# A change to a kernel

A Trainium2 kernel in raw Bass. Each change is traced through the code before it is run; then its result is given, and at the end why.

## The inputs

From the reference program:

~~~python
D_MODEL = 2048
BATCH = 1
SEQ = 256
DEPTH = 1
MEM_LEN = 256
RWKV_HEADS = 16
RWKV_HEAD_DIM = 64
RWKV_WIDTH = RWKV_HEADS * RWKV_HEAD_DIM
ATT_Q_HEADS = 16
ATT_KV_HEADS = 4
ATT_HEAD_DIM = 64
ATT_WIDTH = ATT_Q_HEADS * ATT_HEAD_DIM
ATT_KV_WIDTH = ATT_KV_HEADS * ATT_HEAD_DIM
MIX_WIDTH = RWKV_WIDTH + ATT_WIDTH
WINDOW = 128
BLOCK = 128
DECAY_RANK = 96
ICLR_RANK = 96
VRES_RANK = 64
GATE_RANK = 256
GN_EPS = 64e-5
RWKV_COLS = 3 * RWKV_WIDTH + 2 * DECAY_RANK + 2 * ICLR_RANK + GATE_RANK
IN_COLS = RWKV_COLS + ATT_WIDTH + 2 * ATT_KV_WIDTH
N_BUCKETS = 32
MAX_DISTANCE = 128
XATT_HEADS = 4
XATT_HEAD_DIM = 128
XATT_WIDTH = XATT_HEADS * XATT_HEAD_DIM
N_GROUPS = 4
EXPERTS_PER_GROUP = 8
TOP_K = 2
D_EXPERT = 512
EPS = 1e-6
NEG_INF = -1e30
kernel_name = "hymba_rwkv7_swa_hmoe_encoder"
~~~

The reference program's inputs, by name, type and shape:

~~~text
x: float32 [1, 256, 2048]
mem: float32 [1, 256, 2048]
w_in: float32 [1, 2048, 5248]
shift_prev: float32 [1, 3712]
shift_next: float32 [1, 3712]
decay_w0: float32 [1, 2, 1024]
decay_w2: float32 [1, 2, 96, 1024]
iclr_a0: float32 [1, 2, 1024]
iclr_a2: float32 [1, 2, 96, 1024]
gate_w2: float32 [1, 256, 1024]
vres_v0: float32 [0, 1024]
vres_w1: float32 [0, 1024, 64]
vres_w2: float32 [0, 64, 1024]
k_k: float32 [1, 1024]
k_a: float32 [1, 1024]
r_k: float32 [1, 1024]
ln_x_gain: float32 [1, 1024]
ln_x_bias: float32 [1, 1024]
att_sink: float32 [1, 16]
att_out_gain: float32 [1, 1024]
rel_bias_table: float32 [32, 16]
w_out: float32 [1, 2048, 2048]
norm_mix: float32 [1, 2048]
norm_xatt: float32 [1, 2048]
mem_norm: float32 [1, 2048]
xatt_wq: float32 [1, 2048, 512]
xatt_wk: float32 [1, 2048, 512]
xatt_wv: float32 [1, 2048, 512]
xatt_wo: float32 [1, 512, 2048]
norm_moe: float32 [1, 2048]
router_coarse_w: float32 [1, 2048, 4]
router_coarse_b: float32 [1, 4]
router_fine_w: float32 [1, 2048, 32]
router_fine_b: float32 [1, 4, 8]
expert_w_gate: float32 [1, 4, 8, 2048, 512]
expert_w_up: float32 [1, 4, 8, 2048, 512]
expert_w_down: float32 [1, 4, 8, 512, 2048]
final_norm: float32 [2048]
~~~

## The kernel

This version passes the check below. Parts that the changes do not touch are left out, as marked.

~~~python
import math
from contextlib import ExitStack
import numpy as np
import concourse.bass as bass
from concourse import mybir
F32 = mybir.dt.float32
I32 = mybir.dt.int32
ALU = mybir.AluOpType
ACT = mybir.ActivationFunctionType
AX = mybir.AxisListType
ds = bass.ds
P = 128
# ... lines 13 to 15 left out
CT = C // P
# ... lines 17 to 74 left out
        self.before = self.base + self.n
# ... lines 76 to 83 left out
def encoder(nc, a, out):
    with ExitStack() as ctx:
# ... lines 86 to 93 left out
        rest = sb("rest", [P, 40 * T])
# ... lines 95 to 171 left out
        W_T1, W_T2, W_T4 = (rest[:, CT * T * n:CT * T * n + CT * T].rearrange("p (k n) -> p k n", n=T) for n in range(3))
# ... lines 173 to 188 left out
        ggf = gg[:].rearrange("p c t -> p (c t)")
        sil, hg, hgT = ggf[:, 0:T], ggf[:, T:2 * T], ggf[:, 2 * T:3 * T]
        OH = ggf[:, 3 * T:3 * T + 4 * CAP].rearrange("p (b e c) -> p b e c", b=2, e=2)
        OHT = ggf[:, 4 * T:6 * T].rearrange("p (e t) -> p e t", e=2)
        tab = tmp[:, 1400:1400 + 3 * NE].rearrange("p (j v) -> p j v", v=3)
        sqp = st[:, 40:48]
        sidx = sb("sidx", [P, 1], I32)
        nblk = sb("nblk", [P, 1], I32)
        def last_duo(d):
            return isinstance(d, int) and d == NE // 2 - 1
        def fin_part(b, h, n):
            o = D // 2 * n + F * h
            return tokA[:, b, o:o + F]
        idle = gg[:, 0:2, :].rearrange("p c t -> p (c t)")
        wrel = nc.dram_tensor("wrel", (AH, 512), F32)
        h_dram = nc.dram_tensor("h_dram", (T, D), F32)
        FIN = ((0, 0, 0), (0, 0, 1), (0, 1, 0), (0, 1, 1), (1, 0, 0), (1, 0, 1), (1, 1, 0), (1, 1, 1))
        COMB_BANK = ((0, 2), (3, 1), (0, 2), (3, 1))
        PREV_BANK = ((2, 3), (5, 7), (2, 3), (5, 7))
        LAST_BANK = ((6, 7), (0, 2), (3, 1), (4, 5))
        w_in = a["w_in"].rearrange("(k p) n -> p k n", p=P)
        w_out = a["w_out"].rearrange("(k p) n -> p k n", p=P)
        RC = 3 * C
        RA = RC + 640
        stream = [(w_in[:, :, RC:RC + 384], 384), (w_in[:, :, RC + 384:RC + 640], 256), (w_in[:, :, RA + C:RA + C + F], F)]
        stream += [(w_in[:, :, RA + F * n:RA + F * n + F], F) for n in range(2)]
        stream += [(w_in[:, :, F * n:F * n + F], F) for n in range(6)]
        stream += [(w_out[:, :, F * n:F * n + F], F) for n in range(4)]
        stream += [(a[n].rearrange("(k p) n -> p k n", p=P), F) for n in ("xatt_wk", "xatt_wv", "xatt_wq")]
        stream += [(a["xatt_wo"].rearrange("(k p) n -> p k n", p=P), D)]
        where = [0, 1, 2] + [(n + 1) % 2 for n in range(3, 11)] + [(n + 1) % 3 for n in range(11, 19)]
        uses = [where[:n + 1].count(where[n]) for n in range(19)]
        static = [where.count(s) for s in range(3)]
        pieces = [8 if n in (3, 4) else 1 for n in range(19)]
        arrived = [16 * sum(pieces[m] for m in range(n + 1) if where[m] == where[n]) for n in range(19)]
        begun = [max(arrived[n] for n in range(19) if where[n] == s) for s in range(3)]
        L_OUT, L_K, L_V, L_Q, L_O = 11, 15, 16, 17, 18
        landed = [sem(f"landed{s}") for s in range(3)]
        used = [sem(f"used{s}") for s in range(3)]
        names = """x_in0 x_in1 first_std first_hn part0 part1 part2 cst_in par_in par_in_pool lora_in rel_in wrel_out bias_in0 bias_in1 x2_in mem_in gain_in route_in
        gathered h_out landed_b up_rest dn_lo dn_hi out_done zeroed prm_tr prm_ok dve_chain dve_chain2 act_chain
        sq_done ln_done std_done rw_nrm rw_vare rw_std hn_done hn_tr hn_ev_a hn_ev_v tile_mm tile_ev tile_sh lora_act
        lora_mm lora_ev v_tr v_ev rel_mm rel_ok sc_mm sc_sum sc_max pr_done pt_tr pt_ev o_mm ya_done ya_sq ya_hn
        ya_tr ya_ev rw_sq rw_n2 rw_bonus_in rw_bon rw_q rw_exp rw_prep rw_n2e rw_y0e rw_gram rw_mask rw_gnow rw_v0 rw_sums rw_pv rw_kv rw_x0
        rw_x0ev rw_pt rw_pte rw_rh rw_tte rw_plus rw_xf rw_xe rw_y0 rw_s rw_se rw_ys rw_yp
        rw_mu rw_dsq rw_var rw_out op_mm op_add xk_mm xk_ev xs_mm xs_max xs_exp xs_p xs_tr xs_trev xo_mm xo_ev
        xw_mm xw_add r_wr r_rows r_tr r_ev r_evv r_mm r_m r_pos r_posok r_oh r_ohv r_tab r_tabok r_cnt r_cntv
        m_gate m_sil m_up m_hg m_tr m_xe m_htr m_hT m_dn m_ya m_yv r_oht r_ohtok r_vals r_pick fin_a row_sum comb added w_part gate_rest fin_o pool_step""".split()
        S = {n: sem(n) for n in names}
        W_ADDS, W_EACH = 48, 12
        def quarter(i, j):
            return lambda n: slot_k(where[L_OUT + n])[:, CT * i:CT * i + CT, T * j:T * j + T]
        W_B11, W_B12, W_B21, W_B22 = quarter(0, 0), quarter(0, 1), quarter(1, 0), quarter(1, 1)
        PLACE = (ring[:, 2, :], ring[:, 0, :], rest[:, 0:SLOT], ring[:, 1, :])
# ... lines 243 to 249 stand in the diff
            return S[name], OLD[name][1] + n
        S["up_half"] = S["part0"]
        S["gate_half"] = S["dn_hi"]
        AHEAD = ((0, xg), (4, rest[:, SLOT:40 * T]), (8, tmp[:, 0:F]), (9, ggf[:, 6 * T:8 * T]), (10, aside))
        def turn_of(quad, m):
            return m if isinstance(quad, int) and quad == 0 and m < 4 else m - 1
        def ahead_of(k):
            k0, home = [x for x in AHEAD if x[0] <= k][-1]
            return home[:, F * (k - k0):F * (k - k0) + F]
        def in_k(p):
            return PLACE[p % 4].rearrange("p (k n) -> p k n", n=F)
        def in_d(p):
            return PLACE[p % 4].rearrange("p (k n) -> p k n", n=D)
        HALF_SEM = (S["x_in0"], S["x_in1"], S["part1"], S["part2"])
        HALF_BASE = 16
        LAST_DOWN = (5, 2, 11, 8)
        block = ctx.enter_context(nc.Block())
        def rows(eng, part, done="par_in"):
            def by(v, n):
                return v.rearrange("(r n) -> r n", n=n)
            todo = [(0, r, by(a[name], P)) for r, name in ((P_MIX, "norm_mix"), (P_XATT, "norm_xatt"), (P_MEM, "mem_norm"), (P_MOE, "norm_moe"))]
            for r, name in ((P_SP, "shift_prev"), (P_SN, "shift_next")):
                todo += [(0, r, by(a[name][0:RC], P)), (2, (r - P_SP) // (P_SN - P_SP), by(a[name][RC:RC + 4 * DR], 4 * DR)),
                         (0, r + 27, by(a[name][RC + 4 * DR:RC + 640], P))]
            todo += [(1, r - P, a[name].rearrange("z (r n) -> (z r) n", n=P)) for r, name in ((P_W0, "decay_w0"), (P_A0, "iclr_a0"))]
            todo += [(1, r - P, by(a[name], P)) for r, name in ((P_KK, "k_k"), (P_KA, "k_a"), (P_RK, "r_k"), (P_LG, "ln_x_gain"),
                                                               (P_LB, "ln_x_bias"), (P_AG, "att_out_gain"))]
            eng.wait_ge(S["zeroed"], 1)
            for i, r, src in todo[part::3]:
                dst = plow[r:r + 1] if i == 2 else praw[r:r + src.shape[0], i, 0:src.shape[1]]
                eng.dma_start(dst, src).then_inc(S[done], 16)
        @block.sync
        def _(sp):
            xv = a["x"].rearrange("(b p) d -> p b d", p=P)
            for b in range(TB):
                sp.dma_start(tokA[:, b], xv[:, b]).then_inc(S[f"x_in{b}"], 16)
            rows(sp, 1)
            for n in range(19):
                s = where[n]
                src, w = stream[n]
                dst = slot_d(s) if w == D else slot_k(s, w)
                if uses[n] > 1:
                    sp.wait_ge(used[s], uses[n] - 1)
                if n == 2:
                    for q, name in ((0, "decay_w2"), (64, "iclr_a2")):
                        sp.dma_start(lw[q:q + 64], a[name].rearrange("z (i j) c -> (z i) j c", j=3)).then_inc(S["lora_in"], 16)
                    sp.dma_start(gw2, a["gate_w2"].rearrange("(k p) c -> p k c", p=P)).then_inc(S["lora_in"], 16)
                    sp.wait_ge(S["prm_tr"], 1)
                if n == 12:
                    sp.wait_ge(S["rw_yp"], CT)
                if n in (3, 4):
                    for j in range(4):
                        d = dst[:, :, P * j:P * j + P].rearrange("p k (e n) -> p k e n", e=2)
                        v = src.rearrange("p k (e j n) -> p k e j n", e=2, j=4)[:, :, :, j, :]
# ... lines 304 to 417 left out
            ov = out.rearrange("(b p) d -> p b d", p=P)
            for b in range(TB):
                for n, done in ((0, "fin_a"), (1, "fin_o")):
                    q = slice(D // 2 * n, D // 2 * n + D // 2)
                    sp.wait_ge(S[done], 2 * b + 2)
                    sp.dma_start(ov[:, b, q], tokA[:, b, q]).then_inc(S["out_done"], 16)
            sp.wait_ge(S["out_done"], 16 * 4)
        @block.gpsimd
        def _(pool):
            pool.memset(warm, 1.0)
            pool.memset(dprm[:, 38:39], EPS)
            pool.memset(praw[:, :, :], 0.0).then_inc(S["zeroed"], 1)
            pool.memset(idle, 0.0)
            pool.memset(raw[:, :, 0:1], 0.0)
            pool.memset(raw[:, :, T + 1:T + 2], 0.0).then_inc(S["zeroed"], 1)
            pool.memset(exps[:, 0:8], 0.0)
            rows(pool, 2, "par_in_pool")
            pool.wait_ge(S["hn_done"], 1)
            pool.memset(tokAf[:, 2048:3072], 0.0).then_inc(S["zeroed"], 1)
            pool.wait_ge(used[2], 1)
            for dst, src in ((bucket, a["bucket"]), (relT, a["rel_bias_table"]), (band, a["band"])):
                pool.dma_start(dst, src).then_inc(S["rel_in"], 16)
            pool.dma_start(sinkb, bass.AP(tensor=a["att_sink"].tensor, offset=0, ap=[[0, P], [1, AH]])).then_inc(S["rel_in"], 16)
            pool.wait_ge(S["rel_ok"], 1)
            pool.dma_start(wrel.ap(), relw).then_inc(S["wrel_out"], 16)
            pool.wait_ge(S["wrel_out"], 16)
            for jq in range(8):
                if jq >= 2:
                    pool.wait_ge(S["sc_sum"], 2 * jq - 2)
                toep = bass.AP(tensor=wrel, offset=512 * (8 * (jq // 4) + jq % 4), ap=[[1, P], [4 * 512, 2], [1, BAND]])
                pool.dma_start(bias[:, jq % 2], toep).then_inc(S[f"bias_in{jq % 2}"], 16)
            pool.wait_ge(S["ya_done"], 18)
            pool.wait_ge(S["ya_sq"], 3)
            pool.memset(late[:, 3072:5632], 0.0).then_inc(S["zeroed"], 1)
            eye = cst[:, IC:IC + CH].unsqueeze(1).broadcast_to([P, 2, CH])
            for n in range(4 * CT):
                pool.wait_ge(S["rw_mask"], n + 1)
                pool.tensor_tensor(PRN[1][:, n % 4, :, 1, :], GB[:, n % 4, :, 0, :], eye, ALU.add).then_inc(S["rw_plus"], 1)
                if n % 4 == 3:
                    for b in range(TB):
                        pool.tensor_tensor(KS[:, b], GK[:, b, :, 1, :], GK[:, 2 + b, :, 1, :], ALU.add).then_inc(S["rw_plus"], 1)
                    for i in range(8):
                        pool.wait_ge(S["rw_pte"], 23 * (n // 4) + 12 + i)
                        pool.tensor_tensor(PI[:, i % 4], PRN[i // 4][:, i % 4, :, 2, :], eye, ALU.add).then_inc(S["rw_plus"], 1)
                    if n // 4 >= 1:
                        k = n // 4 - 1
                        pool.wait_ge(S["rw_out"], k + 1)
                        pool.wait_ge(S["ya_ev"], CT)
                        pool.tensor_tensor(W_S1[:, k], W_S3[:, k], W_A22[:, k], ALU.add).then_inc(S["w_step"], 1)
                        pool.wait_ge(*later("w_step", 2 * k + 1))
                        pool.tensor_tensor(W_S2[:, k], W_S1[:, k], W_A11[:, k], ALU.subtract).then_inc(S["w_step"], 1)
                        pool.tensor_tensor(W_S3[:, k], W_A11[:, k], W_S3[:, k], ALU.subtract).then_inc(S["w_s"], 1)
                        pool.wait_ge(*later("w_step", 2 * k + 2))
                        pool.tensor_tensor(W_S4[:, k], W_A12[:, k], W_S2[:, k], ALU.subtract).then_inc(S["w_s"], 1)
# ... lines 472 to 477 stand in the diff
            pool.dma_start(gain_moe, a["norm_moe"].rearrange("(p k) -> p k", p=P)).then_inc(S["route_in"], 16)
            pool.dma_start(rb[:, 0:NG], bass.AP(tensor=a["bc"].tensor, offset=0, ap=[[0, P], [1, NG]])).then_inc(S["route_in"], 16)
            pool.dma_start(rb[:, NG:NR], bass.AP(tensor=a["bf"].tensor, offset=0, ap=[[0, P], [1, NE]])).then_inc(S["route_in"], 16)
            for n in range(8):
                q, b = n // 2, n % 2
                pool.wait_ge(S["xw_add"], n + 1)
                pool.tensor_copy(tokB[:, b, :].rearrange("p (k q) -> p k q", k=KD)[:, :, 32 * q:32 * q + 32],
                                 tokA[:, b, F * q:F * q + F].rearrange("p (q k) -> p k q", k=KD)).then_inc(S["r_rows"], 1)
            pool.wait_ge(S["r_mm"], 1)
            pool.memset(xg, 0.0).then_inc(S["zeroed"], 1)
            pool.wait_ge(S["zeroed"], 5)
            pool.wait_ge(S["h_out"], 16 * TB)
            def gather():
                pool.indirect_dma_start(xg, None, h_dram.ap(), bass.IndirectOffsetOnAxis(sidx[:, 0:1], 0),
                                        bounds_check=T - 1, oob_is_err=False).then_inc(S["gathered"], 16)
            pool.wait_ge(S["r_cnt"], 1)
            pool.wait_ge(S["m_tr"], 1)
            gather()
            pool.wait_ge(S["r_cntv"], 1)
            blocks = pool.value_load(nblk[0:1, 0:1], min_val=1, max_val=T // CAP)
            with pool.Fori(0, blocks) as b:
                def following(duo, first=False):
                    pool.wait_ge(S["gathered"], 16 * duo + 16)
                    pool.sem_inc(S["pool_step"], 1)
                    pool.wait_ge(S["r_cnt"], duo + 2)
                    pool.wait_ge(S["m_tr"], 4 * duo + 5)
                    pool.sem_inc(S["pool_step"], 1)
                    if first:
                        pool.wait_ge(S["w_part"], 7 * b + 7)
                        pool.sem_inc(S["pool_step"], 1)
                        pool.memset(xg, 0.0).then_inc(S["zeroed"], 1)
                        pool.wait_ge(S["zeroed"], b + 6)
                        pool.sem_inc(S["pool_step"], 1)
                    gather()
                following(b * (NE // 2), first=True)
                with pool.Fori(1, NE // 2) as d:
                    following(b * (NE // 2) + d)
            pool.wait_ge(S["gathered"], blocks * (8 * NE) + 16)
        def stat(n, k):
            return st[:, n * 6 + 2 * k:n * 6 + 2 * k + 2]
        NORMS = [(tokA, tokB, tokB, hnT, P_MIX), (memtok, memjunk, memtok, memT, P_MEM),
                 (tokA, tokB, tokB, hnT, P_XATT)]
        S_BANK = (4, 0)
        KEYS_AT = (16, 17, 22, 23)
        WO_BANK, TR_BANK = (0, 1, 2, 3, 4, 5, 0, 1), (0, 1, 2, 3, 4, 5, 2, 3)
        @block.scalar
        def _(act):
            ac = Chain(act, S["act_chain"])
            A = nc.scalar.activation
            act.dma_start(cst[:], a["cst"]).then_inc(S["cst_in"], 16)
            rows(act, 0)
            def log_and_exp():
                nc.scalar.add_instruction(mybir.InstLoadActFuncSet(name=nc.get_next_instruction_name(), act_func_set_id=LOG_EXP_SET))
            log_and_exp()
# ... lines 532 to 593 left out
            def pt_out(i):
                act.wait_ge(S["pt_tr"], i + 1)
                if i >= 2:
                    act.wait_ge(S["o_mm"], i - 1)
                A(probT[:, i % 2].rearrange("p e b q -> p (e b q)"), ps[:, 6 + i % 2, :], ACT.Copy).then_inc(S["pt_ev"], 1)
            def exp_scores(i):
                jq, qb = i // 2, i % 2
                act.wait_ge(S["sc_max"], i + 1)
# ... lines 602 to 605 left out
                ins.then_inc(S["pr_done"], 1)
# ... lines 607 to 630 left out
            for j in range(24):
# ... lines 632 to 636 left out
                if j == 17:
                    act.wait_ge(S["sc_sum"], 17)
# ... lines 639 to 835 left out
        def _(dve):
# ... lines 837 to 890 left out
            def biased(i):
# ... lines 892 to 897 left out
                if i >= 2:
                    dve.wait_ge(S["pt_tr"], i - 1)
# ... lines 900 to 902 left out
                V.scalar_tensor_tensor(pr, ps[:, 4 + i % 2, :].rearrange("p (e j) -> p e j", e=2), 0.125,
                                       bias[:, jq % 2, :, keys], ALU.mult, ALU.add).then_inc(S["sc_sum"], 1)
                dve.wait_ge(S["sc_sum"], i + 1)
                dc.link(V.tensor_reduce(negm[:, qb, hs], pr, AX.X, ALU.max))
                dc.link(V.tensor_tensor(negm[:, qb, hs], negm[:, qb, hs], sinkb[:, hs], ALU.max))
                V.tensor_scalar(negm[:, qb, hs], negm[:, qb, hs], -1.0, None, ALU.mult).then_inc(S["sc_max"], 1)
# ... lines 909 to 918 left out
            dve.wait_ge(S["sc_max"], 16)
            V.tensor_tensor(skt, negm, sinkb.unsqueeze(1).broadcast_to([P, 2, AH]), ALU.add).then_inc(S["sc_sum"], 1)
# ... lines 921 to 946 left out
            def about():
                dc.sync()
                for z in range(2):
                    thb = th[:, 4 * z:4 * z + 4].unsqueeze(2).broadcast_to([P, NCH, CH])
                    q = ew[:, (Q0, CS1)[z]].rearrange("p (c t) -> p c t", c=NCH)
                    dc.add(V.tensor_tensor(q, ew[:, CS0 + z].rearrange("p (c t) -> p c t", c=NCH), thb, ALU.subtract))
                dc.add(V.tensor_tensor(exps[:, 16:19], th[:, 0:3], th[:, 1:4], ALU.add))
                dc.add(V.tensor_tensor(exps[:, 28:31], th[:, 4:7], th[:, 5:8], ALU.add))
            def before(p):
                dc.sync()
                dc.add(V.tensor_tensor(ew[:, QA], ew[:, Q0], tile_of(sw[:, 0], p), ALU.subtract))
                V.tensor_tensor(ew[:, Q1], tile_of(sw[:, 1], p), ew[:, CS1], ALU.subtract).then_inc(S["rw_q"], 1)
# ... lines 959 to 979 left out
                dve.wait_ge(S["rw_exp"], 2 * p + z + 1)
                dc.sync()
                er, ea = (E_R0, E_A0) if z == 0 else (E_R1, E_A1)
                dc.add(V.scalar_tensor_tensor(AR[:, z, 0, :], ew[:, KKR], -1.0, ew[:, ea], ALU.mult, ALU.mult))
                dc.add(V.tensor_tensor(AR[:, z, 1, :], tile_of(rkv, p), ew[:, er], ALU.mult))
            def products_bk(p, z, signal=True):
                eb = E_B0 if z == 0 else E_B1
                dc.add(V.tensor_tensor(BT[:, z, :], ew[:, KKR], ew[:, eb], ALU.mult))
                dc.link(V.tensor_tensor(KT[:, z, :], ew[:, KD0 + z], ew[:, eb], ALU.mult))
                ins = V.tensor_tensor(BT[:, z, :], BT[:, z, :], tile_of(aa[:, z], p), ALU.mult)
                if z == 1 and signal:
                    ins.then_inc(S["rw_prep"], 1)
                else:
                    dc.link(ins)
            def products_out(z):
                gb = gam[:, 4 * z:4 * z + 4].unsqueeze(2).broadcast_to([P, NCH, CH])
                for m, src in ((0, BT), (1, KT)):
                    ins = V.tensor_tensor(BKh[:, m, z, :].rearrange("p (c t) -> p c t", c=NCH),
                                          src[:, z, :].rearrange("p (c t) -> p c t", c=NCH), gb, ALU.mult)
                    dc.add(ins)
            def deviation(p, src):
                dve.wait_ge(S["rw_yp"], p + 1)
                dc.link(V.scalar_tensor_tensor(DEV, src, -1.0 / 64, Yp, ALU.mult, ALU.add))
                V.tensor_tensor(DSQ, DEV, DEV, ALU.mult).then_inc(S["rw_dsq"], 1)
            def variance(src):
                V.tensor_scalar(VAR, src, 1.0 / 64, GN_EPS, ALU.mult, ALU.add).then_inc(S["rw_vare"], 1)
            def inverse_std(p):
                dve.wait_ge(S["rw_std"], 2 * p + 2)
            def normed_head(p):
                dc.sync()
                dc.link(V.tensor_tensor(DEV, DEV, VAR, ALU.mult))
                dc.add(V.tensor_scalar(DEV, DEV, of(P_LG, p), of(P_LB, p), ALU.mult, ALU.add))
            def gated(p):
                dc.sync()
                dc.link(V.tensor_tensor(DEV, DEV, BNS, ALU.add))
                V.tensor_tensor(tile_of(gg, p), DEV, tile_of(gg, p), ALU.mult).then_inc(S["rw_out"], 1)
            def quotients(p):
                dve.wait_ge(S["rw_exp"], 2 * p)
                for z in range(2):
                    sums(p, z)
                middles()
                about()
                before(p)
            def mask(p, g):
                z = g // 2
                mk = cst[:, MK + P * z:MK + P * z + P].unsqueeze(1).unsqueeze(1).broadcast_to([P, 2, 2, P])
                dve.wait_ge(S["rw_gram"], 4 * p + g + 1)
                V.tensor_tensor(GG[:, g].rearrange("p e i m t -> p e i (m t)"),
                                ps[:, 2 * g:2 * g + 2, 0:T].rearrange("p e (i n) -> p e i n", i=2), mk, ALU.mult).then_inc(S["rw_mask"], 1)
            def w_t1(n):
                dve.wait_ge(landed[where[L_OUT + n]], arrived[L_OUT + n])
                if n >= 1:
                    dve.wait_ge(S["op_mm"], 7 * (n - 1) + 4)
                V.tensor_tensor(W_T1, W_B12(n), W_B11(n), ALU.subtract).then_inc(S["w_t"], 1)
# ... lines 1034 to 1049 stand in the diff
                dve.wait_ge(S["rw_sums"], p + 1)
                if not first:
                    deviation(p - 1, ps[:, 6, T:2 * T])
                if not last:
                    square_sums(ps[:, 7, T:2 * T])
                mask(p, 3)
                dc.add(V.tensor_copy(RH.rearrange("p (z b) t -> p z (b t)", z=2), AR[:, :, 1, :]))
                if not last:
                    for part in range(2):
                        scaled_keys(p + 1, part)
                if next_:
                    quotients(p + 2)
                dve.wait_ge(S["rw_pt"], 24 * p + 8)
                if not first:
                    variance(ps[:, 7, T:2 * T])
                V.tensor_copy(PRN[0][:, 3].rearrange("p e k n -> p e (k n)"), ps[:, 6:8, 0:3 * CH]).then_inc(S["rw_pv"], 1)
                if not last:
                    key_norms(p + 1)
                    unit_keys()
                    products_ar(p + 1, 0)
                    products_bk(p + 1, 0)
                if not first:
                    inverse_std(p - 1)
                    normed_head(p - 1)
# ... lines 1074 to 1081 stand in the diff
                    products_bk(p + 1, 1)
                dve.wait_ge(S["rw_gnow"], p + 1)
                for g in range(4):
                    z, b = g // 2, g % 2
                    dve.wait_ge(S["rw_rh"], 4 * p + g + 1)
                    if g == 3 and not last:
                        bonus(p + 1, ps[:, 5, T:2 * T])
                    rh = RH[:, g, :].rearrange("p (c t) -> p c t", c=2)
                    dc.add(V.tensor_tensor(rh, rh, ps[:, 2 * g:2 * g + 2, 0:CH], ALU.add))
                    c = 1 - b
                    V.scalar_tensor_tensor(TT[:, g, :], cst[:, IC:IC + CH], gam_now[:, 4 * z + 1 + b:4 * z + 2 + b],
                                           ps[:, 2 * g + c, P:P + CH], ALU.mult, ALU.add).then_inc(S["rw_tte"], 1)
                dve.wait_ge(S["rw_y0"], 2 * p + 2)
                V.tensor_copy(Yp.rearrange("p (c t) -> p c t", c=NCH), ps[:, 0:4, T:T + CH]).then_inc(S["rw_y0e"], 1)
                if next_:
                    keys(p + 2)
                if not last:
                    dve.wait_ge(S["rw_prep"], p + 2)
                    for z in range(2):
                        products_out(z)
                    dve.wait_ge(S["rw_tte"], 4 * p + 4)
                    V.tensor_copy(gam_now, gam).then_inc(S["rw_gnow"], 1)
                dc.sync()
                dve.wait_ge(S["rw_y0e"], p + 1)
                dve.wait_ge(S["rw_ys"], 6 * p + 6)
                dc.link(V.tensor_tensor(Yp[:, CH:T], Yp[:, CH:T], ps[:, 5, T + CH:2 * T], ALU.add))
                V.tensor_tensor(Yp[:, 0:T - CH], Yp[:, 0:T - CH], ps[:, 7, T:2 * T - CH], ALU.add).then_inc(S["rw_yp"], 1)
            projected(19)
            keys(0)
            for z in range(2):
                sums(0, z)
            middles()
            about()
            before(0)
            projected(20)
            dve.wait_ge(S["std_done"], 1)
            for b in range(TB):
                V.tensor_scalar(ya[:, b, :], ya[:, b, :], stat(4, 2)[:, b:b + 1], None, ALU.mult).then_inc(S["ya_hn"], 1)
            projected(21)
            dve.wait_ge(S["rw_n2"], 1)
            square_sums(ps[:, 7, 0:T])
            for part in range(2):
                scaled_keys(0, part)
            bonus_terms(0)
            projected(22)
            key_norms(0)
            unit_keys()
            for z in range(2):
                products_ar(0, z)
                products_bk(0, z, signal=False)
            dc.sync()
            V.tensor_copy(gam_now, gam).then_inc(S["rw_gnow"], 1)
            dve.wait_ge(S["rw_gnow"], 1)
            for z in range(2):
# ... lines 1136 to 1140 left out
            projected(23)
            for n in range(4):
                dve.wait_ge(S["v_tr"], n + 1)
                V.tensor_copy(Vtok[:, n % 2, F * (n // 2):F * (n // 2) + F], ps[:, 6 + n % 2, :]).then_inc(S["v_ev"], 1)
            keys(1)
            quotients(1)
            pair_(0, True, False, True)
            PER = 41
            with dve.Fori(0, CT - 3) as i:
                dc.enter(i, PER)
                pair_(i + 1, False, False, True)
                dc.leave(PER, CT - 3)
            pair_(CT - 2, False, False, False)
            pair_(CT - 1, False, True, False)
            dve.wait_ge(S["rw_mu"], 1)
            deviation(CT - 1, ps[:, 7, 0:T])
            dve.wait_ge(S["rw_var"], 1)
            variance(ps[:, 7, T:2 * T])
            inverse_std(CT - 1)
            normed_head(CT - 1)
            gated(CT - 1)
            dve.wait_ge(S["rw_out"], CT)
            V.tensor_tensor(W_S1[:, CT - 1], W_S3[:, CT - 1], W_A22[:, CT - 1], ALU.add).then_inc(S["w_s7"], 1)
            dve.wait_ge(*later("w_s7", 1))
            V.tensor_tensor(W_S2[:, CT - 1], W_S1[:, CT - 1], W_A11[:, CT - 1], ALU.subtract).then_inc(S["w_s7"], 1)
            V.tensor_tensor(W_S3[:, CT - 1], W_A11[:, CT - 1], W_S3[:, CT - 1], ALU.subtract).then_inc(S["w_s7"], 1)
            dve.wait_ge(*later("w_s7", 2))
            V.tensor_tensor(W_S4[:, CT - 1], W_A12[:, CT - 1], W_S2[:, CT - 1], ALU.subtract).then_inc(S["w_s7"], 1)
            def w_op(dst, x, y):
                dve.wait_ge(S["op_add"], w_ops[0])
                w_ops[0] += 1
                ins = V.tensor_copy(dst, x) if y is None else V.tensor_tensor(dst, x, y, ALU.add)
                ins.then_inc(S["op_add"], 1)
            def product(i):
                return ps[:, i, 0:T]
            def w_add(n, b, j, x):
                o = F * n + T * j
                w_op(tokA[:, b, o:o + T], tokA[:, b, o:o + T], x)
            w_ops = [0]
            dve.wait_ge(S["x2_in"], 16)
            for n in range(4):
                if n == 0:
                    dve.wait_ge(S["op_mm"], 1)
                    w_add(n, 0, 0, product(2))
                    dve.wait_ge(S["op_mm"], 2)
                    w_add(n, 1, 0, product(4))
                    dve.wait_ge(S["op_mm"], 3)
                    w_op(W_U, product(1), None)
                    w_add(n, 0, 0, W_U)
                    dve.wait_ge(S["op_mm"], 4)
                    w_add(n, 0, 1, product(5))
                    w_add(n, 1, 1, product(5))
                    w_t1(n + 1)
                    dve.wait_ge(S["op_mm"], 5)
# ... lines 1195 to 1208 stand in the diff
                w_add(n, 0, 0, W_U)
                dve.wait_ge(S["op_mm"], 7 * n + 2)
                w_add(n, 0, 0, product(2))
                dve.wait_ge(S["op_mm"], 7 * n + 3)
                w_op(W_U, W_U, product(6))
                w_add(n, 0, 1, W_U)
                dve.wait_ge(S["op_mm"], 7 * n + 4)
                w_add(n, 0, 1, product(5))
                w_add(n, 1, 1, product(5))
                if n < 3:
                    w_t1(n + 1)
                dve.wait_ge(S["op_mm"], 7 * n + 5)
                w_op(W_U, W_U, product(7))
                w_add(n, 1, 0, W_U)
# ... lines 1223 to 1235 stand in the diff
            normed(2)
            turned(2)
            for h in range(XH):
                dve.wait_ge(S["xs_mm"], h + 1)
                m_ = exps[:, 8 + 2 * h:10 + 2 * h]
                dc.link(V.tensor_reduce(m_, ps[:, 2 + h % 2, :].rearrange("p (b m) -> p b m", b=2), AX.X, ALU.max))
                V.tensor_scalar(m_, m_, -XD ** -0.5, None, ALU.mult).then_inc(S["xs_max"], 1)
                dve.wait_ge(S["xs_exp"], 2 * h + 2)
                dn = exps[:, 16 + 2 * h:18 + 2 * h]
                dc.link(V.reciprocal(dn, dn))
                for b in range(TB):
                    V.tensor_scalar(xp[:, h, b, :], xp[:, h, b, :], dn[:, b:b + 1], None, ALU.mult).then_inc(S["xs_p"], 1)
            def rs(o, n):
                return rt[:, o:o + 2 * n].rearrange("p (b n) -> p b n", b=2)
            def wide(x, n):
                return x.broadcast_to([P, 2, n])
            lg = rs(0, NR)
            def row_rstd():
                dve.wait_ge(S["sq_done"], 14)
                V.tensor_reduce(stat(3, 0), sqp.rearrange("p (b q) -> p b q", b=2), AX.X, ALU.add).then_inc(S["row_sum"], 1)
                dve.wait_ge(S["std_done"], 4)
            def logits(b):
                dve.wait_ge(S["r_mm"], b + 1)
                dc.add(V.scalar_tensor_tensor(lg[:, b], ps[:, 6 + b, 0:NR], stat(3, 2)[:, b:b + 1], rb, ALU.mult, ALU.add))
            dve.wait_ge(S["route_in"], 80)
            gains = prm[:, P_MOE:P_MOE + KD].unsqueeze(2).broadcast_to([P, KD, NR])
            V.tensor_tensor(wr, wr, gains, ALU.mult).then_inc(S["r_wr"], 1)
            for n in range(8):
                b, q = n % 2, slice(F * (n // 2), F * (n // 2) + F)
                dve.wait_ge(S["xw_mm"], n + 1)
                V.tensor_tensor(tokA[:, b, q], tokA[:, b, q], ps[:, WO_BANK[n], :], ALU.add).then_inc(S["xw_add"], 1)
            dve.sem_inc(S["m_xe"], 2)
            dve.wait_ge(S["r_tr"], 8)
            V.tensor_copy(hnT[:, 12:14, P:2 * P], ps[:, 3, 0:2 * P].rearrange("p (k t) -> p k t", t=P)).then_inc(S["r_evv"], 1)
            row_rstd()
            logits(0)
            logits(1)
            dc.sync()
            cl, fl = lg[:, :, 0:NG], lg[:, :, NG:NR].rearrange("p b (g x) -> p b g x", g=NG)
            mx, ce = rs(72, 1), rs(100, NG)
            before_ = cst[:, LT:LT + 64].rearrange("p (x y) -> p x y", x=8)
            def ranks(x, n, pairs, out_):
                over = [P, 2, n, n]
                mine, other = x.unsqueeze(3).broadcast_to(over), x.unsqueeze(2).broadcast_to(over)
                dc.add(V.tensor_tensor(pairs[:, :, :, n:2 * n], other, mine, ALU.is_equal))
                dc.add(V.tensor_tensor(pairs[:, :, :, 0:n], other, mine, ALU.is_gt))
                dc.sync()
                for b in range(TB):
                    dc.add(V.tensor_tensor(pairs[:, b, :, n:2 * n], pairs[:, b, :, n:2 * n], before_[:, 0:n, 0:n], ALU.mult))
                dc.sync()
                dc.link(V.tensor_reduce(out_, pairs, AX.X, ALU.add))
            def pairs_of(n):
                return rt[:, 260:260 + 4 * n * n].rearrange("p (b x y) -> p b x y", b=2, x=n)
            rank, goh = rs(80, EPG), rs(110, NG)
# ... lines 1290 to 1316 left out
            dc.add(V.tensor_tensor(ce, cl, wide(mx, NG), ALU.subtract))
# ... lines 1318 to 1321 left out
            V.tensor_tensor(rs(108, 1), f2, f1, ALU.subtract).then_inc(S["r_m"], 1)
# ... lines 1323 to 1456 left out
        def _(pe):
# ... lines 1458 to 1563 left out
            def scores(i):
                jq, qb = i // 2, i % 2
                if i >= 2:
                    pe.wait_ge(S["sc_sum"], i - 1)
                mm(ps[:, 4 + i % 2, :], qT[:, jq, P * qb:P * qb + P], kx[:, jq // 4].rearrange("p e t -> p (e t)"), start=True, stop=True).then_inc(S["sc_mm"], 1)
            def turn_p(i):
                pe.wait_ge(S["pr_done"], i + 1)
                if i >= 2:
                    pe.wait_ge(S["pt_ev"], i - 1)
# ... lines 1573 to 1576 left out
                ins.then_inc(S["pt_tr"], 1)
            def values(i):
                G = i // 8
                pe.wait_ge(S["pt_ev"], i + 1)
# ... lines 1581 to 1781 left out
                    ins.then_inc(S["rw_s"], 1)
                def outputs(i, z):
                    c, g, h = chunk(i + 1, z)
                    for e in range(2):
                        q = half_of(e)
                        ins = mm(ps[q, 5 + 2 * z, T + CH * c:T + CH * c + CH], SS[q, z, i % 2, :], RH[q, g, CH * h:CH * h + CH],
                                 start=True, stop=True)
                    ins.then_inc(S["rw_ys"], 1)
                inputs(0)
                pe.wait_ge(S["rw_y0e"], p + 1)
                inputs(1)
                for i in range(3):
                    if i < 2:
                        pe.wait_ge(S["rw_kv"], 2 * p + i + 1)
                    for z in range(2):
                        pe.wait_ge(S["rw_se"], 6 * p + 2 * i + z + 1)
                        if i < 2:
                            carried(i + 1, z)
                        outputs(i, z)
                    if i == 0:
                        inputs(2)
            for p in range(CT):
                pair_(p, p == 0, p == CT - 1)
            pe.wait_ge(S["rw_yp"], CT)
            mm(ps[:, 7, 0:T], ones2, Yp, start=True, stop=True).then_inc(S["rw_mu"], 1)
            def product(n, i, lhs, rhs, ks=range(CT)):
                if n >= 1 and ks[0] == 0:
                    pe.wait_ge(S["op_add"], W_EACH * (n - 1) + (W_READ if n >= 2 else W_READ0)[i])
                for k in ks:
                    ins = mm(ps[:, i, 0:T], lhs[:, k], rhs[:, k], start=k == 0, stop=k == CT - 1)
                if ks[-1] == CT - 1:
                    ins.then_inc(S["op_mm"], 1)
            W_READ0 = {2: 1, 4: 2, 1: 3, 5: 6, 6: 7, 3: 9, 7: 10}
            W_READ = {1: 1, 2: 3, 6: 4, 5: 7, 7: 8, 3: 11, 4: 12}
            first, final = range(CT - 1), range(CT - 1, CT)
            landing(L_OUT)
            pe.wait_ge(*later("w_t", 4))
            pe.wait_ge(*later("w_s", 2 * (CT - 1)))
            product(0, 1, W_A11, W_B11(0), first)
            pe.wait_ge(S["rw_dsq"], CT)
            mm(ps[:, 7, T:2 * T], ones2, DSQ, start=True, stop=True).then_inc(S["rw_var"], 1)
            product(0, 2, W_A12, W_B21(0))
            product(0, 4, W_A22, W_T4)
            product(0, 5, W_S1, W_T1, first)
            pe.wait_ge(S["rw_out"], CT)
            product(0, 1, W_A11, W_B11(0), final)
            pe.wait_ge(*later("w_s7", 4))
            product(0, 5, W_S1, W_T1, final)
            product(0, 6, W_S2, W_T2)
            product(0, 3, W_S4, W_B22(0))
            product(0, 7, W_S3, W_B12(0))
            pe.wait_ge(S["op_mm"], 7)
            pe.sem_inc(used[where[L_OUT]], 1)
            for n in range(1, 4):
# ... lines 1836 to 1848 stand in the diff
            pe.wait_ge(S["op_add"], W_ADDS)
            pe.wait_ge(S["hn_done"], 2)
            turn(1)
            pe.wait_ge(S["hn_ev_a"], 8)
            pe.wait_ge(S["hn_ev_v"], 8)
            def features(n, x, count):
                landing(n)
                s = where[n]
                for f in range(4):
                    for k in range(KD):
                        ins = mm(ps[:, f, 0:T], slot_k(s)[:, k, P * f:P * f + P], x[:, k, :], start=k == 0, stop=k == KD - 1)
                    ins.then_inc(S["xk_mm"], 1)
                pe.wait_ge(S["xk_mm"], count)
                pe.sem_inc(used[s], 1)
            features(L_K, memT, 4)
            landing(L_V)
            for b in range(TB):
                for k in range(KD):
                    ins = mm(ps[:, 4 + b, :], memT[:, k, P * b:P * b + P], slot_k(where[L_V])[:, k, :], start=k == 0, stop=k == KD - 1)
                ins.then_inc(S["xk_mm"], 1)
            pe.wait_ge(S["xk_mm"], 6)
            pe.sem_inc(used[where[L_V]], 1)
            pe.wait_ge(S["xk_ev"], 6)
            pe.wait_ge(S["hn_done"], 3)
            turn(2)
            pe.wait_ge(S["hn_ev_a"], 12)
            pe.wait_ge(S["hn_ev_v"], 12)
            def scored(h):
                pe.wait_ge(S["xk_ev"], 7 + h)
                if h >= 2:
                    pe.wait_ge(S["xs_exp"], 2 * h - 2)
                for b in range(TB):
                    ins = mm(ps[:, 2 + h % 2, T * b:T * b + T], qxT[:, h, P * b:P * b + P], kxT[:, h, :], start=True, stop=True)
                ins.then_inc(S["xs_mm"], 1)
            def head_turn(h):
                pe.wait_ge(S["xs_p"], 2 * h + 2)
                if h >= 2:
                    pe.wait_ge(S["xs_trev"], h - 1)
                for m in range(TB):
                    for b in range(TB):
                        o = T * m + P * b
                        ins = tr(ps[:, 4 + h % 2, o:o + P], xp[:, h, b, P * m:P * m + P], ident)
                ins.then_inc(S["xs_tr"], 1)
            def valued(h):
                pe.wait_ge(S["xs_trev"], h + 1)
                if h >= 2:
                    pe.wait_ge(S["xo_ev"], h - 1)
                for m in range(TB):
                    ins = mm(ps[:, 6 + h % 2, 0:T], vx[:, m, P * h:P * h + P], xpT[:, h, m, :], start=m == 0, stop=m == 1)
                ins.then_inc(S["xo_mm"], 1)
            landing(L_Q)
            for f in range(XH + 1):
                if f < XH:
                    if f >= 2:
# ... lines 1903 to 2192 left out
~~~

## The check

Each version is built for the chip and then run in the instruction-level simulator with its race detector on. The run must end, and the outputs must be finite and agree with the reference within bounds. A version can fail by a data race, a semaphore race, a deadlock, NaN or inf, wrong values, a read of memory that it has not written, or a refusal by the build. The simulator fills memory that was never written with NaN and refuses most reads of bytes that still belong to an earlier tile.

## Change 1, to the kernel above

~~~diff
--- before.py
+++ after.py
@@ -243,7 +243,7 @@
         PLACE_SEM = (landed[2], landed[0], S["landed_b"], landed[1])
         PLACE_BASE = (begun[2], begun[0], 0, begun[1])
         PLACE_USES = (3 * NE // 4, 3 * NE // 4, 3 * NE // 4, 3 * NE // 4 - 1)
-        OLD = {"w_s": ("sc_sum", 17), "w_step": ("sc_max", 16), "w_t": ("pr_done", 16), "w_s7": ("pt_tr", 16)}
+        OLD = {"w_s": ("sc_sum", 17), "w_step": ("sc_max", 16), "w_t": ("pr_done", 16), "w_s7": ("pt_tr", 16), "w_p": ("pt_ev", 16)}
         for name, (old, _) in OLD.items():
             S[name] = S[old]
         def later(name, n):
@@ -472,6 +472,12 @@
             pool.wait_ge(S["rw_tte"], 4 * CT)
             pool.dma_start(tokA[:], a["x"].rearrange("(b p) d -> p b d", p=P)).then_inc(S["x2_in"], 16)
             pool.dma_start(memtok, a["mem"].rearrange("(b p) d -> p b d", p=P)).then_inc(S["mem_in"], 16)
+            for n in range(1, 4):
+                pool.wait_ge(*later("w_t", 2 * n + 3))
+                pool.tensor_tensor(W_B12(n), W_B22(n), W_B12(n), ALU.subtract).then_inc(S["w_p"], 1)
+                pool.wait_ge(*later("w_t", 2 * n + 4))
+                pool.wait_ge(S["op_mm"], 2 if n == 1 else 7 * n)
+                pool.tensor_tensor(W_T4, W_B21(n), W_T2, ALU.subtract).then_inc(S["w_p"], 1)
             pool.wait_ge(S["hn_tr"], 16)
             pool.dma_start(wr[:, :, 0:NG], a["wc"].rearrange("(k p) n -> p k n", p=P)).then_inc(S["route_in"], 16)
             pool.dma_start(wr[:, :, NG:NR], a["wf"].rearrange("(k p) n -> p k n", p=P)).then_inc(S["route_in"], 16)
@@ -1034,16 +1040,12 @@
             def w_t2(n):
                 if n >= 1:
                     dve.wait_ge(S["op_mm"], 7 * (n - 1) + (5 if n == 1 else 3))
-                dve.wait_ge(*later("w_t", 4 * n + 1))
+                dve.wait_ge(*later("w_t", 2 * n + 2 * (n >= 1) + 1))
                 V.tensor_tensor(W_T2, W_B22(n), W_T1, ALU.subtract).then_inc(S["w_t"], 1)
-            def w_t3(n):
-                dve.wait_ge(*later("w_t", 4 * n + 1))
-                V.tensor_tensor(W_B12(n), W_B22(n), W_B12(n), ALU.subtract).then_inc(S["w_t"], 1)
-            def w_t4(n):
-                if n >= 1:
-                    dve.wait_ge(S["op_mm"], 7 * (n - 1) + (2 if n == 1 else 7))
-                dve.wait_ge(*later("w_t", 4 * n + 2))
-                V.tensor_tensor(W_T4, W_B21(n), W_T2, ALU.subtract).then_inc(S["w_t"], 1)
+            def w_t34():
+                dve.wait_ge(*later("w_t", 2))
+                V.tensor_tensor(W_B12(0), W_B22(0), W_B12(0), ALU.subtract).then_inc(S["w_t"], 1)
+                V.tensor_tensor(W_T4, W_B21(0), W_T2, ALU.subtract).then_inc(S["w_t"], 1)
             def pair_(p, first, last, next_):
                 for g in range(3):
                     mask(p, g)
@@ -1074,8 +1076,9 @@
                     gated(p - 1)
                 dc.add(V.tensor_copy(BNS, ew[:, BON]))
                 if last:
-                    for t in (w_t1, w_t2, w_t3, w_t4):
-                        t(0)
+                    w_t1(0)
+                    w_t2(0)
+                    w_t34()
                 if not last:
                     bonus_terms(p + 1)
                     products_ar(p + 1, 1)
@@ -1195,14 +1198,12 @@
                     w_op(W_U, W_U, product(6))
                     w_add(n, 0, 1, W_U)
                     w_t2(n + 1)
-                    w_t3(n + 1)
                     dve.wait_ge(S["op_mm"], 6)
                     w_add(n, 0, 1, product(3))
                     dve.wait_ge(S["op_mm"], 7)
                     w_op(W_U, W_U, product(7))
                     w_add(n, 1, 0, W_U)
                     w_add(n, 1, 1, W_U)
-                    w_t4(n + 1)
                     continue
                 dve.wait_ge(S["op_mm"], 7 * n + 1)
                 w_op(W_U, product(1), None)
@@ -1223,13 +1224,10 @@
                 w_add(n, 1, 1, W_U)
                 if n < 3:
                     w_t2(n + 1)
-                    w_t3(n + 1)
                 dve.wait_ge(S["op_mm"], 7 * n + 6)
                 w_add(n, 0, 1, product(3))
                 dve.wait_ge(S["op_mm"], 7 * n + 7)
                 w_add(n, 1, 0, product(4))
-                if n < 3:
-                    w_t4(n + 1)
                 if n == 1:
                     normed(1)
             turned(1)
@@ -1836,13 +1834,13 @@
                 landing(L_OUT + n)
                 product(n, 1, W_A11, W_B11(n))
                 product(n, 2, W_A12, W_B21(n))
-                pe.wait_ge(*later("w_t", 4 * n + 2))
+                pe.wait_ge(*later("w_t", 2 * n + 4))
                 product(n, 6, W_S2, W_T2)
                 product(n, 5, W_S1, W_T1)
-                pe.wait_ge(*later("w_t", 4 * n + 3))
+                pe.wait_ge(*later("w_p", 2 * n - 1))
                 product(n, 7, W_S3, W_B12(n))
                 product(n, 3, W_S4, W_B22(n))
-                pe.wait_ge(*later("w_t", 4 * n + 4))
+                pe.wait_ge(*later("w_p", 2 * n))
                 product(n, 4, W_A22, W_T4)
                 pe.wait_ge(S["op_mm"], 7 * n + 7)
                 pe.sem_inc(used[where[L_OUT + n]], 1)
~~~

### Trace

1. The hunks in order.
- `OLD` gains `"w_p": ("pt_ev", 16)`, a second use of the semaphore `pt_ev`.
- Pool gains a loop for n = 1..3 that writes `W_B12(n)` and `W_T4`. It reads `W_B22(n)`, `W_B21(n)` and `W_T2`, waits on `w_t` and `op_mm`, and increments `w_p` twice a trip.
- `w_t2` waits for a new `w_t` count. `w_t3` and `w_t4` become `w_t34()`, for n = 0 only.
- `pair_` for `last` calls `w_t1(0)`, `w_t2(0)`, `w_t34()`.
- DVE n = 0 body loses `w_t3(1)` and `w_t4(1)`; the n ≥ 1 body loses `w_t3(n + 1)` and `w_t4(n + 1)`.
- PE waits on `w_t` 2n+4, `w_p` 2n-1 and `w_p` 2n.

2. Does `w_p` begin at the right base? `pt_out(i)` increments `pt_ev` once per i, and PE's `values(i)` waits `pt_ev` i+1, so sixteen score blocks leave 16. Pool's first increment follows `w_t` 5, far past the attention phase. The reuse has one incrementer per phase, and the printed `pt_ev` waits are at most 16. It closes at `"w_p": ("pt_ev", 16)`.

3. `w_t` counts by hand. `w_t1(0)` gives 1. `w_t2(0)` waits 2·0+0+1 = 1 and gives 2. `w_t34` waits 2 and gives 3 and 4. `w_t1(1)` gives 5, `w_t2(1)` waits 5 and gives 6; then 7, 8 for n = 2 and 9, 10 for n = 3. Pool waits 2n+3 = 5, 7, 9 and 2n+4 = 6, 8, 10. PE waits 4, then 6, 8, 10. All are reached, and each names the intended step.

4. `w_t34`: the second instruction reads `W_T2`, and the wait for 2 orders it after `w_t2(0)`. The first one overwrites `W_B12(0)`, read by `w_t1(0)`, which is covered too. PE waits `later("w_t", 4)` before the first product.

5. Pool's first instruction, `W_B12(n) = W_B22(n) - W_B12(n)`. Has the slot landed? `w_t1(n)` waits `landed[...]` before it increments, and Pool waits for that increment, so the data is there and `w_t1`'s read of `W_B12` is complete. PE reads it in `product(n, 7, W_S3, W_B12(n))` after `w_p` 2n-1. That is 1, 3, 5, the first increment of each trip. This closes.

6. Pool's second instruction overwrites `W_T4`. The earlier reader is `product(n-1, 4, W_A22, W_T4)`. For n = 0 the PE order of increments is: product 2 → 1, product 4 → 2, product 1 → 3, product 5 → 4, product 6 → 5, product 3 → 6, product 7 → 7. So `op_mm` 2 covers it. For later n the order is 1, 2, 6, 5, 7, 3, 4, so product 4 of n-1 is 7n: 14 and 21. Both match `2 if n == 1 else 7 * n`. Its input `W_T2` is written by `w_t2(n)`, count 2n+4, which is waited for. The new PE wait `w_p` 2n orders the reading product.

7. Slot release: `used[...]` is incremented after `op_mm` 7n+7. That is product 4, which waited `w_p` 2n, so both Pool instructions of the trip are done with the slot by then.

8. Legality: fp32 SBUF operands on Pool, no PSUM. The passing code already has `pool.tensor_tensor` with `ALU.subtract` on W operands. Nothing is refused on sight.

9. Deadlock? Pool's loop stands after the `x2_in` and `mem_in` DMAs, which DVE needs, and before the `route_in` loads. Pool trip 1 needs `w_t` 6 and `op_mm` 2. DVE's `w_t2(1)` needs `op_mm` 5, which PE gives without `w_p`. PE's n = 1 needs `w_p` 1 and 2. Trip 3 needs `w_t` 10 and `op_mm` 21, and PE reaches 21 with `w_p` 4. The chain advances. `normed(1)` at n = 1 relies on lines left out, but the `mem_in` load is issued before the loop.

10. Now the reverse hazard: `W_T2` is a single buffer, written by DVE and since this change read by Pool. In the old code `w_t4(n)` read it on DVE and PE waited on that step. What stops `w_t2(n+1)` from overwriting `W_T2` while Pool's `W_T4 = W_B21(n) - W_T2` of trip n still reads it?

11. For n = 1 → 2, the lines before the write are `dve.wait_ge(S["op_mm"], 7 * (n - 1) + (5 if n == 1 else 3))`, which with n = 2 is `op_mm` 10, and the `w_t` wait for 7, DVE's own `w_t1(2)`. Above the call stands `dve.wait_ge(S["op_mm"], 7 * n + 5)` = 12. In the PE order, 10 is product(1, 6), the PE reader of `W_T2`, and 12 is product(1, 7). Product 7 waited only `w_p` 1, the first Pool instruction of trip 1.

12. The second Pool instruction of trip 1 gives `w_p` 2. Only `pe.wait_ge(*later("w_p", 2 * n))` looks at it, before product(1, 4), whose completion is `op_mm` 14. DVE waits for 14 only after `w_t2(2)`, at `7 * n + 7`. Its `op_add` waits are on its own increments. No printed path leads from `w_p` 2 to the write of `W_T2`.

13. The same for n = 2 → 3: `w_t2(3)` runs after `op_mm` 19 (product(2, 7), which needs `w_p` 3), while Pool's read gives `w_p` 4, seen through `op_mm` 21. It is unordered again. For n = 0 → 1 the reader is DVE's own `w_t34`; PE's `w_t` 4 followed by `op_mm` 5 orders it.

14. Can order follow otherwise? Pool and DVE are separate engines with their own instruction streams, ordered only by semaphores, as the Trainium skill's architecture page says. Pool's read starts after `w_t` 6 and its first subtract; each covers CT·T elements, and Pool is the slower engine for two-input work. In time the read may often end first, because several products lie between, but no semaphore says so.

15. `W_T1`: Pool does not read it. `w_t1(n+1)` waits `op_mm` 7n+4, product 5, and the earlier `w_t2` read is behind PE's `w_t` wait. No second fault there.

16. Weighing: the counts, slot release, `W_T4` and `W_B12` hold. The removed same-engine read of `W_T2` left a write-after-read between Pool and DVE with no edge, on trips 1 and 2. The race detector should report it whatever the timing; wrong values would come only if the overlap really occurs. The forecast is a data race on `W_T2`.

Verdict before the run: it fails with a data race (chance of passing: 8 in 100).

### Result

The version failed with a data race.

~~~text
RaceCondition: Single-core race (core 0)
WRITE(rest) without proper synchronization with prior op READ(rest) which is Pool instruction #177, but this WRITE is only synchronized with Pool instructions through #176.
Prior Instruction I-847 :  PL TensorTensor wait:S[op_mm]>=2 out=[dt.float32@rest_set+4096:[[10240, 128], [1, 2048]]] in=[dt.float32@ring_set+12288:[[24576, 128], [512, 8], [1, 256]], dt.float32@rest_set+2048:[[10240, 128], [1, 2048]]] op=AluOpType.subtract  update:S[pt_ev]++1
Current Instruction I-3336 : DVE TensorTensor wait:S[pr_done]>=23 out=[dt.float32@rest_set+2048:[[10240, 128], [1, 2048]]] in=[dt.float32@ring_set+20736:[[24576, 128], [512, 8], [1, 256]], dt.float32@rest_set:[[10240, 128], [1, 2048]]] op=AluOpType.subtract  update:S[pr_done]++1
~~~

## Trying a fix

Steps 10 to 12 found it: I-847, Pool #177, is trip 1's `W_T4` subtract reading `W_T2`; I-3336, waiting `pr_done` 23 = 16 + 7, is `w_t2(2)`. Pool #176 gives only `w_p` 1. `w_t2(n)` needs `w_p` 2(n-1), which also mends step 13's overwrite.

~~~diff
--- before.py
+++ after.py
@@ -1041,4 +1041,6 @@
                 if n >= 1:
                     dve.wait_ge(S["op_mm"], 7 * (n - 1) + (5 if n == 1 else 3))
+                if n >= 2:
+                    dve.wait_ge(*later("w_p", 2 * (n - 1)))
                 dve.wait_ge(*later("w_t", 2 * n + 2 * (n >= 1) + 1))
                 V.tensor_tensor(W_T2, W_B22(n), W_T1, ALU.subtract).then_inc(S["w_t"], 1)
~~~

`w_t2(2)` and `w_t2(3)` now wait for `w_p` 2 and 4, the Pool reads of `W_T2`. Those reads need only `w_t` 6 with `op_mm` 2, and `w_t` 8 with `op_mm` 14, all reached before the respective DVE wait, so no cycle appears. Later `w_p` increments follow the counted ones on Pool. The remaining risk is a second fault in left-out lines, such as a later use of `pt_ev`. Chance of passing: 88 in 100.

The patched version passed the check.

The run confirms that the patched version builds, ends and passes, though it was not run on a chip. The patch cures the fault: each wait names the reader's own increment, and `w_t2(3)` is mended too, though no run tested that wait alone. The subtractions stay on Pool. What it gives up is `w_t2(n)` starting while Pool still reads `W_T2`, an overlap that one buffer cannot allow.

## Why change 1 failed

The rule is that a single buffer may be overwritten only after every earlier reader of it has finished, which for a reader on another engine takes a wait that reaches, directly or through other engines, that reader's own increment or one ordered after it; the Trainium skill's architecture overview says that engines are ordered only through semaphores. Before the change `w_t4(n)` stood on DVE ahead of `w_t2(n + 1)`, and its `w_t` increment was counted by the wait before that write.

On a chip no semaphore orders the pair. The Trainium skill's SBUF page says a DVE instruction with two SBUF inputs fully blocks behind a started Pool instruction that reads SBUF, which may hide it; it does not guarantee that Pool starts first. Not run, so the harm is unclear.

The trace in hindsight. The cause is the one forecast. Steps 10 to 12 decided it, and the counts of `w_t`, `op_mm` and `w_p` in them hold when recounted. Step 13's overwrite by `w_t2(3)` was not reported, because the run stopped at n = 2; the patched version's wait for `w_p` 4 covers it. The pass also supports the closes in steps 2, 3, 6 and 9 within the simulator. Step 2 rested partly on left-out `pt_ev` lines, and step 9 on left-out `normed(1)` lines.

To carry over. When an instruction that reads a single buffer moves to another engine, find the next write of that buffer and check that its waits reach, directly or through other engines, that reader's own increment or one ordered after it, not merely an earlier increment of the same engine.
